# A change to a kernel

A Trainium2 kernel in raw Bass. Each change is traced through the code before it is run; then its result is given, and at the end why.

## The inputs

From the reference program:

~~~python
D_MODEL = 1024
BATCH = 1
SEQ = 512
DEPTH = 1
ROPE_THETA = 10000.0
RMS_EPS = 1e-6
NEG_INF = -1e30
MLA_HEADS = 8
MLA_Q_RANK = 256
MLA_KV_RANK = 128
MLA_NOPE_DIM = 64
MLA_ROPE_DIM = 32
MLA_V_DIM = 64
MLA_QK_DIM = MLA_NOPE_DIM + MLA_ROPE_DIM
MLA_WIDTH = MLA_HEADS * MLA_V_DIM
Q_BLOCK = 128
DIL_CONFIGS = ((128, 1), (512, 4), (2048, 16))
DIL_GROUPS = len(DIL_CONFIGS)
DIL_HEADS_PER_GROUP = 8
DIL_HEAD_DIM = 64
DIL_HEADS = DIL_GROUPS * DIL_HEADS_PER_GROUP
DIL_QKV_WIDTH = DIL_HEADS * DIL_HEAD_DIM
DIL_WIDTH = DIL_HEADS_PER_GROUP * DIL_HEAD_DIM
IN_SPLITS = (MLA_Q_RANK, MLA_KV_RANK, MLA_ROPE_DIM, MLA_WIDTH,
             DIL_QKV_WIDTH, DIL_QKV_WIDTH, DIL_QKV_WIDTH, DIL_WIDTH,
             D_MODEL, D_MODEL)
IN_WIDTH = sum(IN_SPLITS)
GRID_W = 64
MEM_TOKENS = 256
MLSTM_HEADS = 4
MLSTM_QK_DIM = 64
MLSTM_V_DIM = 128
MLSTM_CHUNK = 64
MLSTM_CONV = 5
NA_HEADS = 8
NA_HEAD_DIM = 32
NA_WIN_ROWS = 8
NA_WIN_COLS = 16
MEM_HEADS = 4
MEM_HEAD_DIM = 64
def setup_inputs(seed=0):
    out = dict(first_inputs(seed))
    for name, value in second_inputs(seed + 1).items():
        if name != "x":
            out[name + "_2"] = value
    return out
def setup_inputs(seed=0):
    import zlib
    import numpy as np
    out = dict(_drawn_inputs(seed))
    spreads = {}
    factors = {'attn_norm_g': 8.0,
     'b_gate': 8.0,
     'mla_q_norm_g': 8.0,
     'mla_kv_norm_g': 8.0,
     'conv_b_2': 30.906,
     'b_igate_2': 64.0,
     'g_na_q_2': 6.801,
     'g_na_k_2': 7.307,
     'rpb_2': 28.524,
     'g_mem_2': 6.6,
     'g_mem_q_2': 8.0,
     'g_mem_k_2': 8.0,
     'g_mlstm_2': 7.412}
    for name, (base, spread) in spreads.items():
        noise = np.random.default_rng([zlib.crc32(name.encode()), seed]).standard_normal(out[name].shape)
        drawn = base * np.exp(spread * noise) if base else spread * noise
        out[name] = __import__('jax').numpy.asarray(drawn.astype(out[name].dtype))
    for name, factor in factors.items():
        out[name] = (out[name] * factor).astype(out[name].dtype)
    return out
~~~

## The kernel

This version passes the check below. Parts that the changes do not touch are left out, as marked.

~~~python
import numpy as np
import concourse.bass as bass
from concourse import mybir
F32 = mybir.dt.float32
F32R = mybir.dt.float32r
I32 = mybir.dt.int32
ALU = mybir.AluOpType
ACT = mybir.ActivationFunctionType
AX = mybir.AxisListType
NEG = -1e30
KB = 1024
P = 128
G_QN, G_KVN, G_BG, G_MIX, G_CW, G_CB, G_ML, G_FFN, G_MEM, G_NAQ, G_NAK, G_MQ, G_MK = (
    0, 2, 3, 19, 27, 47, 51, 55, 63, 71, 72, 73, 74)
G_ROWS = 75
# ... lines 16 to 19 left out
    band = np.where(np.abs(c[None, :] - 128 - p[:, None]) <= 64, 0.0, NEG).astype(np.float32)
# ... lines 21 to 43 left out
        self.own = own
        self.met = {}
        self.n = 0
    def wait_ge(self, sem, value):
        if self.met.get(sem.name, 0) < value:
            self.met[sem.name] = value
            self.eng.wait_ge(sem, value)
    def keep(self, ins):
        self.n += 1
        ins.then_inc(self.own, 1)
        return self.n
def merge(main, n_main, side, n_side, lead=0):
    done = k = 0
    while done < min(lead, n_main):
        done += 1
        next(main, None)
    for _ in side:
        k += 1
        while done < n_main * k // n_side:
            done += 1
            next(main, None)
    for _ in main:
        pass
def drive(gen):
    for _ in gen:
        pass
def advance(gen, n):
    for _ in range(n):
# ... lines 72 to 92 left out
def program(nc, a, out):
    sems = {}
    def S(name):
        if name not in sems:
            sems[name] = nc.alloc_semaphore(name)
        return sems[name]
# ... lines 99 to 102 left out
    sp = Queue(nc.sync, S("sp_own"))
    tensor, scalar, vector, gpsimd, sync = nc.tensor, nc.scalar, nc.vector, nc.gpsimd, nc.sync
    top = [16512]
    def fixed(name, shape, dt=F32):
# ... lines 107 to 117 left out
    IDENT = fixed("IDENT", [P, P])
    BAND = fixed("BAND", [P, 384])
    BLK = fixed("BLK", [P, P])
    GT = fixed("GT", [P, G_ROWS])
# ... lines 122 to 132 left out
    def at(name, kb, shape, dt=F32):
        off = arena + int(kb * KB)
        assert off % 32 == 0
        assert off + 4 * int(np.prod(shape[1:])) <= 229344, name
        return nc.alloc_sbuf_tensor_at(name, shape, dt, offset=off)
    PS = nc.alloc_psum_tensor("PS", [P, 8, 512], F32)
    D = [0, 1, 2, 3]
    A0, A1, AT, AO = 4, 5, 6, 7
    def bank(i):
        return PS[:, i, :]
# ... lines 143 to 150 left out
    NM, DEN = sc(32), sc(32)
# ... lines 152 to 155 left out
    NM2, DEN2 = sc(48), sc(48)
    ss3, RFFN = sc(8), sc(4)
    X = at("X", 24.5, [P, 4, 1024])
# ... lines 159 to 179 left out
    E = at("E", 0, [P, 2, 512])
    ET = at("ET", 4, [P, 2, 512])
    ET2 = at("ET2", 89.5, [P, 2, 512])
    EB = [E[:, 0, :], E[:, 1, :], ET[:, 0, :], ET[:, 1, :], ET2[:, 0, :], ET2[:, 1, :]]
    ZS = at("ZS", 8, [P, 4, 512])
    OM = at("OM", 16, [P, 4, 512])
# ... lines 186 to 190 left out
    N1 = at("N1", 40.5, [P, 4, 528])
# ... lines 192 to 198 stand in the diff
    QKV = {1: qkv_set("Ga", 65.5), 2: qkv_set("Gb", 40.5), 0: qkv_set("Gc", 65.5)}
    ATH = at("ATH", 24.5, [P, 4, 512], F32R)
    ATL = at("ATL", 32.5, [P, 4, 512], F32R)
    YA = at("YA", 89.5, [P, 8, 512])
    X1 = at("X1", 24.5, [P, 4, 1024])
    TS = [at("TS0", 0, [P, 4, 512]), at("TS1", 8, [P, 4, 512])]
    DTH = at("DTH", 73, [P, 4, 512], F32R)
    DTL = at("DTL", 81, [P, 4, 512], F32R)
    MH = at("MH", 40.5, [P, 8, 512], F32R)
    ML = at("ML", 57, [P, 8, 512], F32R)
# ... lines 209 to 217 left out
    KMT = at("KMT", 16.25, [P, 2, 256])
# ... lines 219 to 225 stand in the diff
    RA = at("RA", 55, [P, 512])
    RM = at("RM", 57, [P, 512])
    RZ = at("RZ", 63, [P, 512])
    ACOL = at("ACOL", 61, [P, 4, 64])
    EMC = at("EMC", 62, [P, 4, 64])
# ... lines 231 to 240 stand in the diff
    HA = at("HA", 49, [P, 4, 512])
# ... lines 242 to 255 stand in the diff
    EML = at("EML", 61, [P, 2, 512], F32R)
# ... lines 257 to 265 left out
    def gcol(i):
        return GT[:, i:i + 1]
    def by_cols(ap):
        return ap.rearrange("p (c r) -> p r c", r=8)
    def by_rows(ap):
        return ap.rearrange("p (r c) -> p r c", r=8)
# ... lines 272 to 279 left out
    UNITS, JOB = [], {}
    mm_n = [0]
    def job(key, W, c0, ncols, nk, kind, x, form="t", nb=4, banks=D, tiles=None, keep=None, pack=None, on_pool=False):
        K = W.shape[0] // P
        us = []
# ... lines 285 to 288 left out
        JOB[key] = dict(us=us, nb=nb, banks=banks, kind=kind, x=x, form=form, keep=keep, K=K, mm=mm_n[0], tiles=tiles)
        mm_n[0] += tiles
    def extra_tiles(key, tiles):
        JOB[key] = dict(mm=mm_n[0], tiles=tiles)
# ... lines 293 to 346 left out
        n, table = 0, {}
        for key, J in JOB.items():
# ... lines 349 to 365 left out
    for key, J in JOB.items():
# ... lines 367 to 378 left out
    def weight_views(u):
        U = UNITS[u]
# ... lines 381 to 383 left out
    def raw_view(u):
        U = UNITS[u]
# ... lines 386 to 390 left out
        src = raw_view(u).rearrange("p k (h c) -> p k h c", h=8)
# ... lines 392 to 425 left out
    def flush(later):
        for _, of, i, _ in later:
            yield "end", of, i, 0
# ... lines 429 to 443 stand in the diff
        return S("turned_hi"), SPLIT[name] + f + 1
    def turned_lo(name, f):
        return S("turned_lo"), SPLIT[name] + f + 1
# ... lines 447 to 449 left out
    def attention(name, E_, ET_, lots, paired, together=0):
        LOTS[name] = dict(E=E_, ET=ET_, lots=lots, paired=paired, together=together)
        SCALED[name] = n_scaled[0]
        n_scaled[0] += len(lots) if together else 0
        BASE[name] = n_lots[0]
        n_lots[0] += len(lots)
        for i, lot in enumerate(lots):
            HEADS[name, i] = n_heads[0]
            n_heads[0] += len(lot["heads"])
    def lots_of(qt, head, groups):
        return [dict(qt=qt, heads=[head(qt, h) for h in hs], first=hs == groups[0], last=hs == groups[-1]) for hs in groups]
    def mla_head(qt, h):
# ... lines 462 to 467 stand in the diff
        def head(qt, h):
            lo, hi = (max(0, qt - 1), min(4, qt + 2)) if g == 0 else (qt, qt + 1)
# ... lines 470 to 472 left out
            return dict(q=Q[0][r, h // 2, qt * P:(qt + 1) * P], k=Q[1][r, h // 2, lo * P:hi * P],
                        w=(hi - lo) * P, mask=mask, v=[Q[2][:, t, h * 64:(h + 1) * 64] for t in range(lo, hi)],
                        nm=st[:, 512 + h:513 + h], den=st[:, 520 + h:521 + h], o=slice(h * 64, (h + 1) * 64))
# ... lines 476 to 505 stand in the diff
        by, n = COPY[name, i]
        return S(by), n
# ... lines 508 to 513 left out
    def lot_end(name, i):
        return HEADS[name, i] + len(LOTS[name]["lots"][i]["heads"])
    STORED, n_st = {}, [0, 0]
    for g in (1, 2):
        for qt in range(4):
# ... lines 519 to 526 left out
    def tensor_engine():
        held = {b: [] for b in range(8)}
# ... lines 529 to 536 left out
        def operand_ready(key, kk):
# ... lines 538 to 546 left out
            elif key == ("out", 0):
                pe.wait_ge(S("merged_lo"), kk + 1)
            elif key == ("out2", 0):
                pe.wait_ge(S("merged_lo"), 8 + kk + 1)
# ... lines 551 to 557 stand in the diff
            kind = JOB[key]["kind"]
# ... lines 559 to 616 left out
        def turn(src, nf, nt, banks, ready, reader, n0=0, of=IDENT):
            for f in range(nf):
                b = banks[f % len(banks)]
                open_bank(b)
                for sem, value in ready:
                    pe.wait_ge(sem, value)
                for t in range(nt):
                    ins = tensor.transpose(PS[:, b, t * P:(t + 1) * P], src(f, t), of[:, :])
                ins.then_inc(S("turned"), 1)
                held[b] = [(S(reader), n0 + f + 1)]
# ... lines 627 to 638 left out
        def attend(name, ready):
# ... lines 640 to 642 left out
            for what, i in attention_walk(len(A["lots"]), A["together"] or 1):
# ... lines 644 to 665 left out
                elif A["together"]:
# ... lines 667 to 671 left out
                    for y in range(len(lot["heads"])):
                        for j in range(w // P):
                            for x in range(i - n + 1, i + 1):
                                s, c = A["lots"][x]["heads"][y], y * w + j * P
                                ins = tensor.matmul(PS[s["rows"], AO, s["o"]], s["v"][j],
# ... lines 677 to 683 stand in the diff
                        open_bank(AO)
                    for n, s in enumerate(lot["heads"]):
                        for j, v in enumerate(s["v"]):
                            c = n * w + j * P
# ... lines 688 to 694 stand in the diff
        tensor.transpose(PS[:, 4, 0:8], GA[0:8, :], IDENT[0:8, 0:8]).then_inc(S("turned"), 1)
        held[4] = [(S("gta"), 1)]
# ... lines 697 to 699 left out
        tensor.transpose(PS[:, 5, 0:G_ROWS], GS[0:G_ROWS, :], IDENT[0:G_ROWS, 0:G_ROWS]).then_inc(S("turned"), 1)
        held[5] = [(S("gt"), 1)]
# ... lines 702 to 792 left out
        for kk in range(8):
# ... lines 794 to 796 left out
        held[5] = [(S("ri"), 1)]
# ... lines 798 to 854 left out
        for j in range(4):
# ... lines 856 to 859 left out
            for i in range(n):
                o = 64 * (2 * j + i)
                for f in range(2):
                    ins = tensor.transpose(PS[:, b, 256 * i + f * P:256 * i + (f + 1) * P], VF[:, f, o:o + P], IDENT[:, :])
# ... lines 864 to 893 stand in the diff
            drive(dense(("out2", n)))
        turn(lambda f, t: X1[:, t, f * P:(f + 1) * P], 8, 4, [4, 5, 6, 7, 0, 1, 2, 3], [(S("res"), RES["out2", 1] + 4)],
# ... lines 896 to 920 left out
    def scalar_engine():
# ... lines 922 to 939 left out
        def split_out(dst, src, name, f, g=1.0):
            act.wait_ge(*turned(name, f))
            scalar.activation(dst, src, ACT.Copy, scale=g).then_inc(S("turned_hi"), 1)
# ... lines 943 to 950 left out
        def tile(key, m):
# ... lines 952 to 954 left out
            if kind == "cq":
                act.wait_ge(S("xn"), 4)
                scalar.activation(CT[:, m, :], PS[:, b, 0:416], ACT.Copy).then_inc(S("ct"), 1)
# ... lines 958 to 964 stand in the diff
                rope_rows(key, m, (0, 1))
            elif kind == "v":
                if key[1] == 0:
                    act.wait_ge(S("attended"), BASE["dil", 2])
# ... lines 969 to 972 left out
            elif kind == "sig":
                if key[0] == "gm":
# ... lines 975 to 977 left out
                    dst, bias = YA[:, 4 * key[1] + m, :], gcol(G_BG + 4 * key[1] + m)
                elif key[0] == "gd":
                    act.wait_ge(S("attended"), BASE["mem"])
                    if key[1] == 1:
# ... lines 982 to 988 stand in the diff
                    if key[2] == 1 and key[1] == 1:
                        act.wait_ge(S("summed"), PLUS["pj", 1, 0] + m + 1)
# ... lines 991 to 997 stand in the diff
                for x, ready, src in ((0, "res", X1), (1, "xf", H2)):
                    act.wait_ge(S(ready), i + 1)
                    if 2 * i + x >= 2:
                        act.wait_ge(S("sq"), 2 * i + x - 1)
# ... lines 1002 to 1062 left out
        def dense(key):
            for what, u, m, k in dense_walk(key, later):
                if what == "step":
                    yield
                elif what == "take":
                    split_all(u)
                elif what == "split":
                    if u < len(UNITS) and steps[u] < 5:
                        split_step(u)
                elif what == "tile":
                    tile(u, m)
                elif what == "end":
                    end(u, m)
# ... lines 1076 to 1179 left out
                end_deferred()
# ... lines 1181 to 1187 stand in the diff
            for key in ("zd", ("gm", 0), ("gm", 1), ("om", 0), ("om", 1)):
                yield from dense(key)
        merge(first_half(), 128, attend(("dil", 0), [(S("attended"), BASE["dil", 0])]), 35, 4)
        def mixture():
# ... lines 1192 to 1195 left out
            for _ in range(6):
                yield
# ... lines 1198 to 1204 stand in the diff
        act.wait_ge(S("mem_in"), 16)
# ... lines 1206 to 1316 left out
        for f in range(4):
            act.wait_ge(*turned("qf", f))
            scalar.activation(by_cols(QF[:, f, :]), by_rows(bank([6, 7, 4, 5][f])), ACT.Copy,
                              scale=gcol(G_NAQ if f < 2 else G_NAK)).then_inc(S("qf"), 1)
        for f in range(2):
            act.wait_ge(*turned("qmf", f))
            scalar.activation(QMF[:, f, :], bank(4 + f), ACT.Copy, scale=gcol(G_MQ)).then_inc(S("qmf"), 1)
        for j in range(4):
            n = min(2, 7 - 2 * j)
            act.wait_ge(*turned("vt", j))
# ... lines 1327 to 1358 stand in the diff
        for n in range(2):
# ... lines 1360 to 1369 left out
    def vector_engine():
# ... lines 1371 to 1389 left out
        def split_out(dst, src, hi, name, f, g=1.0):
            dve.wait_ge(*turned_hi(name, f))
            vector.scalar_tensor_tensor(dst, src, g, hi.bitcast(F32), ALU.mult, ALU.subtract).then_inc(S("turned_lo"), 1)
        def head_rms(src, nh, d):
            i = n_head[0]
            n_head[0] += 1
# ... lines 1396 to 1404 stand in the diff
            dve.wait_ge(S("hrs"), i + 1)
            v = src.rearrange("p (h d) -> p h d", h=nh)
            return vector.tensor_tensor(v, v, ss.unsqueeze(2).broadcast_to([P, nh, d]), ALU.mult)
        rms = {}
        def tile(key, m):
            J = JOB[key]
# ... lines 1411 to 1417 stand in the diff
                if e < 2:
# ... lines 1419 to 1423 left out
            elif kind == "times":
                dst, of = (YA, ("gm", key[1])) if key[0] == "om" else (Y, ("gt", 0, key[2]))
# ... lines 1426 to 1432 stand in the diff
                dve.wait_ge(S("sig"), SIG[of] + m + 1)
                vector.tensor_tensor(dst[:, m, :], dst[:, m, :], bank(b), ALU.mult).then_inc(S("gated"), 1)
# ... lines 1435 to 1489 left out
        def dense(key):
            for what, u, m, k in dense_walk(key, later):
                if what == "step":
                    yield
                elif what == "take":
                    split_all(u)
                elif what == "split":
                    if u < len(UNITS) and steps[u] < 5:
                        split_step(u)
                elif what == "tile":
                    tile(u, m)
                elif what == "end":
                    end(u, m)
# ... lines 1503 to 1505 left out
        def attend(name, ready):
            A = LOTS[name]
            for sem, value in ready:
                dve.wait_ge(sem, value)
# ... lines 1510 to 1517 stand in the diff
                    ins = vector.tensor_scalar(e[:, c], e[:, c], s["den"], None, ALU.mult)
                ins.then_inc(S("scaled"), 1)
            for what, i in attention_walk(len(A["lots"]), A["together"] or 1):
# ... lines 1521 to 1523 left out
                lot, n = A["lots"][i], lot_no(name, i)
                e, et, w, qt = A["E"][i % 2], A["ET"][i % len(A["ET"])], lot["heads"][0]["w"], lot["qt"]
# ... lines 1526 to 1528 left out
                elif what == "scores":
# ... lines 1530 to 1538 stand in the diff
                            if i >= 2:
                                dve.wait_ge(S("probsT"), n - 2)
                            if name == "na":
                                dve.wait_ge(S("tb"), (1, 2, 2, 3)[qt])
# ... lines 1543 to 1550 left out
                        vector.tensor_copy(et[:, c], PS[:, AT, c]).then_inc(S("pT_dve"), 1)
                elif lot["last"] and name == "mla":
                    c = slice(qt * P, (qt + 1) * P)
                    dve.wait_ge(S("attended"), n)
                    dve.wait_ge(S("zs"), 4)
# ... lines 1556 to 1573 stand in the diff
        dve.wait_ge(*turned("ga", 0))
# ... lines 1575 to 1584 left out
        dve.wait_ge(*turned("gt", 0))
# ... lines 1586 to 1591 stand in the diff
        k = dve.keep(vector.tensor_copy(POSF[:, :], POSI[:, :]))
# ... lines 1593 to 1688 left out
                end_deferred()
# ... lines 1690 to 1696 stand in the diff
        def first_half():
# ... lines 1698 to 1702 left out
        def mixture():
# ... lines 1704 to 1727 left out
            for t in range(4):
# ... lines 1729 to 1740 left out
                dve.wait_ge(S("zs"), 4 + t + 1)
                vector.tensor_tensor(OM[:, t, :], OM[:, t, :], ZS[:, t, :], ALU.mult).then_inc(S("gdil"), 1)
                yield
# ... lines 1744 to 1750 stand in the diff
        for t in range(2):
            dve.wait_ge(S("scales"), SCALES["mem"] + t + 1)
# ... lines 1753 to 1871 left out
        def first_branch():
# ... lines 1873 to 1903 stand in the diff
            drive(dense(("out2", n)))
# ... lines 1905 to 1930 left out
    def gpsimd_engine():
# ... lines 1932 to 1989 left out
        def dense(key):
            for what, u, m, k in dense_walk(key, later):
                if what == "step":
                    yield
                elif what == "take":
                    split_all(u)
                elif what == "split":
                    if u < len(UNITS) and steps[u] < 5:
                        split_step(u)
                elif what == "tile":
                    tile(u, m)
                elif what == "end":
                    end(u, m)
# ... lines 2003 to 2124 left out
        for key in ("naqk", "nqm", "nav"):
            drive(dense(key))
        end_deferred()
        def first_branch():
# ... lines 2129 to 2138 stand in the diff
            yield from dense(("gt", 0, 1))
            for n in range(2):
                yield from dense(("pj", 0, n))
# ... lines 2142 to 2148 stand in the diff
        merge(first_branch(), 96, bias_tables(), 3, 24)
        for n in range(2):
# ... lines 2151 to 2163 left out
    def sync_engine():
# ... lines 2165 to 2190 left out
        def second_layer():
            sp.wait_ge(*mm_end(("od", 1)))
            sync.dma_start(WIF[:, :, :], w2[:, 1536:1552].rearrange("(k p) n -> p k n", p=P)).then_inc(S("if_in"), 16)
            for i, nm in enumerate(("b_igate_2", "b_fgate_2")):
                for d in range(2):
                    r = 64 * i + 32 * d
# ... lines 2197 to 2216 stand in the diff
            if u >= NRAW:
                sp.wait_ge(*rest_of(u - NRAW, UNITS[u - NRAW]["parts"] - 1))
# ... lines 2219 to 2225 left out
        sp.wait_ge(S("y_out"), 8 * 16)
    tensor_engine()
    scalar_engine()
# ... lines 2229 to 2240 stand in the diff
        arrays[f"in_{name}"] = v
# ... lines 2242 to 2246 left out
~~~

## The check

Each version is built for the chip and then run in the instruction-level simulator with its race detector on. The run must end, and the outputs must be finite and agree with the reference within bounds. A version can fail by a data race, a semaphore race, a deadlock, NaN or inf, wrong values, a read of memory that it has not written, or a refusal by the build. The simulator fills memory that was never written with NaN and refuses most reads of bytes that still belong to an earlier tile. The race detector takes semaphore waits and drains, with what follows from them, as order. Queue order serves between TensorE's matmuls and transposes, except in the row-tile case below; on another engine it does not order a compute instruction's write after an earlier compute instruction's read, whatever the distance. It also counts as data races, when nothing orders them, two engines on one PSUM bank and 32-partition quadrant, reads included; two matmuls from different row tiles of one tiling mode into one bank and quadrant; and two Pool instructions in which different Q7 cores both read or both write the same 16 partitions, the cores being counted from each operand's start partition. A wait on an engine's compute instruction covers its earlier compute instructions. Most reads of SBUF or PSUM bytes last written under another tensor's name are refused, padding included.

## Change 1, to the kernel above

~~~diff
--- before.py
+++ after.py
@@ -192,7 +192,6 @@
     N2 = at("N2", 48.75, [P, 4, 528])
     NN = [N0, N1, N2]
     maxima_dram = nc.dram_tensor("maxima_rows", [2, 4, 512], F32, kind="Internal").ap()
-    by_row = nc.dram_tensor("bias_by_row", [8, 8, 63, 8], F32, kind="Internal").ap()
     scr = [nc.dram_tensor(f"scratch{g}", [512, 528], F32, kind="Internal").ap() for g in (1, 2)]
     def qkv_set(name, kb):
         return (at(name + "q", kb, [P, 4, 512]), at(name + "k", kb + 8, [P, 4, 512]), at(name + "v", kb + 16, [P, 4, 512]))
@@ -219,7 +218,7 @@
     VM = at("VM", 18.25, [P, 2, 256])
     QMT = at("QMT", 20.25, [P, 4, 256])
     KM = at("KM", 81, [P, 2, 256])
-    SQ = at("SQ", 59, [P, 512])
+    SQ = [at("SQ0", 59, [P, 512]), at("SQ1", 93, [P, 512])]
     RI = at("RI", 49, [P, 512])
     RF = at("RF", 51, [P, 512])
     RL = at("RL", 53, [P, 512])
@@ -231,10 +230,10 @@
     CI = at("CI", 0, [P, 4, 516])
     QK = at("QK", 8.125, [P, 4, 512])
     V1 = at("V1", 40.5, [P, 4, 516])
-    OS = at("OS", 92.5, [P, 4, 512])
+    OS = at("OS", 97, [P, 4, 512])
     SG = at("SG", 87, [P, 512])
     NAQK = at("NAQK", 0, [P, 4, 512])
-    VF = at("VF", 100.5, [P, 2, 512])
+    VF = at("VF", 89, [P, 2, 512])
     MB = at("MB", 65, [P, 4, 512])
     XD = at("XD", 63, [P, 2, 2, P])
     WT = at("WT", 73, [P, 8, 512])
@@ -242,14 +241,14 @@
     QF = at("QF", 73, [P, 4, 512])
     QMF = at("QMF", 8.125, [P, 2, 512])
     SBW = [at(f"SBW{i}", 8.125 + 2 * i + (0.125 if i > 1 else 0), [P, 512]) for i in range(4)]
-    SB = [at(f"SB{i}", 8.125 + i + (0.125 if i > 3 else 0), [P, 256]) for i in range(8)]
+    SB = [at(f"SB{i}", 20.25 + 2 * i, [P, 512]) for i in range(2)]
     WINDOW = at("WINDOW", 0, [P, 3, 256])
     HMH = at("HMH", 40.5, [P, 4, 512], F32R)
     HML = at("HML", 65, [P, 4, 512], F32R)
     Y = at("Y", 89, [P, 8, 512])
-    ON = at("ON", 0, [P, 4, 256])
-    OQ = at("OQ", 4, [P, 4, 256])
-    TB = [at("TB0", 49, [P, 8, 256]), at("TB1", 81, [P, 8, 256]), at("TB2", 57, [P, 8, 256])]
+    ON = at("ON", 16.25, [P, 2, 512])
+    OQ = at("OQ", 4, [P, 2, 512])
+    TB = [at("TB0", 81, [P, 8, 256]), at("TB1", 57, [P, 8, 256]), at("TB2", 49, [P, 8, 256])]
     NTH = at("NTH", 49, [P, 2, 512], F32R)
     NTL = at("NTL", 53, [P, 2, 512], F32R)
     EMH = at("EMH", 57, [P, 2, 512], F32R)
@@ -429,15 +428,13 @@
         later.clear()
     TURN, n_turn = {}, 0
     for name, n in (("ga", 1), ("x", 8), ("gt", 1), ("ct", 3), ("kr", 1), ("dt", 4), ("mt", 8), ("h2", 8),
-                    ("rows", 1), ("kmt", 2), ("qf", 4), ("qmf", 2), ("vt", 4), ("hm", 4), ("nt", 2), ("em", 2),
-                    ("h3", 8)):
+                    ("rows", 1), ("kmt", 2), ("qf", 4), ("qmf", 2), ("vt", 4), ("hm", 4), ("h3", 8)):
         TURN[name] = n_turn
         n_turn += n
     def turned(name, f):
         return S("turned"), TURN[name] + f + 1
     SPLIT, n_split = {}, 0
-    for name, n in (("x", 8), ("ct", 3), ("dt", 4), ("mt", 8), ("h2", 8), ("hm", 4), ("nt", 2), ("em", 2),
-                    ("h3", 8)):
+    for name, n in (("x", 8), ("ct", 3), ("dt", 4), ("mt", 8), ("h2", 8), ("hm", 4), ("h3", 8)):
         SPLIT[name] = n_split
         n_split += n
     def turned_hi(name, f):
@@ -462,6 +459,7 @@
         return dict(q=MQ[0:96, h, qt * P:(qt + 1) * P], k=MK[0:96, h, :], w=512, mask=None,
                     v=[MV[:, t, h * 64:(h + 1) * 64] for t in range(4)],
                     nm=NM[:, 8 * qt + h:8 * qt + h + 1], den=DEN[:, 8 * qt + h:8 * qt + h + 1],
+                    dens=DEN[:, 8 * qt + h:8 * qt + h + 1],
                     rows=slice(64 * (h % 2), 64 * (h % 2) + 64), o=slice(h // 2 * P, h // 2 * P + P))
     def dil_head(g):
         Q = QKV[g]
@@ -476,30 +474,33 @@
         return head
     def mem_head(qt, h):
         r = slice(64 * (h % 2), 64 * (h % 2) + 64)
+        x = 32 + 4 * qt + 2 * (h % 2) + h // 2
         return dict(q=QMF[r, h // 2, qt * P:(qt + 1) * P], k=KMT[r, h // 2, :], w=256, mask=None,
                     v=[VM[:, t, 64 * h:64 * h + 64] for t in range(2)],
-                    nm=NM2[:, 32 + 4 * qt + h:33 + 4 * qt + h], den=DEN2[:, 32 + 4 * qt + h:33 + 4 * qt + h],
-                    o=slice(64 * h, 64 * h + 64))
+                    nm=NM2[:, x:x + 1], den=DEN2[:, x:x + 1], nms=NM2[:, x - h // 2:x - h // 2 + 2],
+                    dens=DEN2[:, x - h // 2:x - h // 2 + 2],
+                    rows=r, o=slice(h // 2 * P, h // 2 * P + P))
     def na_head(m, h):
         k0 = (0, 64, 192, 256)[m]
         r = slice(32 * (h % 4), 32 * (h % 4) + 32)
+        x = 8 * m + 2 * (h % 4) + h // 4
         return dict(q=QF[r, h // 4, m * P:(m + 1) * P], k=QF[r, 2 + h // 4, k0:k0 + 256], w=256,
                     mask=TB[(0, 1, 1, 2)[m]][:, h, :],
                     v=[VT[:, k0 // 64 + j, 32 * h:32 * h + 32] for j in (0, 2)],
-                    nm=NM2[:, 8 * m + h:8 * m + h + 1], den=DEN2[:, 8 * m + h:8 * m + h + 1],
-                    o=slice(32 * h, 32 * h + 32))
+                    nm=NM2[:, x:x + 1], den=DEN2[:, x:x + 1], dens=DEN2[:, x - h // 4:x - h // 4 + 2],
+                    rows=r, o=slice(h // 4 * P, h // 4 * P + P))
     def every_qt(head, groups):
         return [lot for qt in range(4) for lot in lots_of(qt, head, groups)]
     attention("mla", EB[0:2], EB[2:6], every_qt(mla_head, [[h] for h in range(8)]), False, 2)
     for g in (1, 2):
         attention(("dil", g), EB[0:2], EB[2:4], every_qt(dil_head(g), [[0, 2, 4, 6], [1, 3, 5, 7]]), True)
     attention(("dil", 0), EB[0:2], EB[2:4], every_qt(dil_head(0), [[h] for h in range(8)]), True)
-    attention("mem", SB[4:6], SB[6:8], every_qt(mem_head, [[h] for h in range(4)]), True)
-    attention("na", SBW[0:2], SBW[2:4], every_qt(na_head, [[0, 4], [1, 5], [2, 6], [3, 7]]), True)
+    attention("mem", SBW[2:4], SB, every_qt(mem_head, [[0, 2], [1, 3]]), True, 2)
+    attention("na", SBW[0:2], SBW[2:4] + SB, every_qt(na_head, [[0, 4], [1, 5], [2, 6], [3, 7]]), True, 4)
     COPY, n_copy = {}, {"pT_act": 0, "pT_dve": 0}
     for name, A in LOTS.items():
         for i in range(len(A["lots"])):
-            by = "pT_act" if i % 2 else "pT_dve"
+            by = "pT_act" if i % 2 or name == "mem" else "pT_dve"
             n_copy[by] += 1
             COPY[name, i] = (by, n_copy[by])
     def copied(name, i):
@@ -551,7 +552,7 @@
             elif key == "kvm":
                 pe.wait_ge(*turned_lo("mt", kk))
             elif kind == "plus":
-                pe.wait_ge(*turned_lo("nt" if key[1] == 1 else "em", kk))
+                pe.wait_ge(S("nt_lo" if key[1] == 1 else "em_lo"), kk + 1)
             elif kind == "up":
                 pe.wait_ge(*turned_lo("h3", kk))
         def released(key, m):
@@ -677,7 +678,7 @@
                                                     A["ET"][x % len(A["ET"])][:, c:c + P], start=j == 0, stop=j == w // P - 1)
                     ins.then_inc(S("attended"), n)
                     if lot["last"]:
-                        held[AO] = [(S("om"), lot["qt"] + 1)]
+                        held[AO] = [(S({"mla": "om", "mem": "oq", "na": "on"}[name]), lot["qt"] + 1)]
                 else:
                     pe.wait_ge(*copied(name, i))
                     if lot["first"]:
@@ -688,7 +689,7 @@
                             ins = tensor.matmul(PS[:, AO, s["o"]], et[:, c:c + P], v, start=j == 0, stop=j == len(s["v"]) - 1)
                     ins.then_inc(S("attended"), 1)
                     if lot["last"]:
-                        held[AO] = [(S({("dil", 0): "n0", "mem": "oq", "na": "on"}.get(name, "staged")),
+                        held[AO] = [(S({("dil", 0): "n0"}.get(name, "staged")),
                                      lot["qt"] + 1 + (4 if name == ("dil", 2) else 0))]
         pe.wait_ge(S("ident_in"), 16)
         pe.wait_ge(S("ga_in"), 16)
@@ -864,30 +865,19 @@
             ins.then_inc(S("turned"), 1)
             held[b] = [(S("vt"), j + 1)]
         def first_branch():
-            g = dense(("gt", 0, 0))
-            for t in range(4):
-                for _ in range(4):
-                    next(g)
-                    yield
-            for f in range(4):
-                turn(lambda _, t: HA[:, t, f * P:(f + 1) * P], 1, 4, [AT], [(S("hg"), 4)], "turned_lo", SPLIT["hm"] + f)
-                next(g)
-                yield
-            yield from g
+            yield from dense(("gt", 0, 0))
+            turn(lambda f, t: HA[:, t, f * P:(f + 1) * P], 4, 4, D, [(S("hg"), 4)], "turned_lo", SPLIT["hm"])
             yield from dense(("gt", 0, 1))
             for n in range(2):
                 yield from dense(("pj", 0, n))
         def both_attentions():
             yield from attend("mem", [(S("qmf"), 2), (S("kmt"), 2)])
             yield from attend("na", [(S("qf"), 4), (S("vt"), 4)])
-        merge(first_branch(), 96, both_attentions(), 38, 4)
+        merge(first_branch(), 96, both_attentions(), 30, 4)
         for n in range(2):
             for j in (1, 2):
                 end_deferred()
                 drive(dense(("gt", j, n)))
-                if n == 0 and j == 1:
-                    turn(lambda f, t: ON[:, t, f * P:(f + 1) * P], 2, 4, [4, 5], [(S("on"), 4)], "turned_lo", SPLIT["nt"])
-                    turn(lambda f, t: OQ[:, t, f * P:(f + 1) * P], 2, 4, [6, 7], [(S("oq"), 4)], "turned_lo", SPLIT["em"])
                 drive(dense(("pj", j, n)))
         end_deferred()
         for n in range(2):
@@ -958,7 +948,10 @@
             elif kind == "z":
                 if key == "zd":
                     act.wait_ge(S("om"), 4)
-                scalar.activation(ZS[:, m, :], bank(b), ACT.Sigmoid).then_inc(S("z_sig"), 1)
+                if key == "zd":
+                    scalar.activation(ZS[:, m, :], bank(b), ACT.Tanh, scale=0.5).then_inc(S("z_sig"), 1)
+                else:
+                    scalar.activation(ZS[:, m, :], bank(b), ACT.Sigmoid).then_inc(S("z_sig"), 1)
             elif kind == "rope":
                 e = ROPE[key] + m
                 act.wait_ge(S("rope_c"), e + 1)
@@ -982,7 +975,8 @@
                         act.wait_ge(S("gdil"), 4)
                     dst, bias = TS[key[1]][:, m, :], gcol(G_BG + 8 + 4 * key[1] + m)
                 elif key[1] == 0:
-                    act.wait_ge(S("hg"), 4)
+                    act.wait_ge(S("hg"), 4 * key[2])
+                    act.wait_ge(S("hsq"), 14)
                     dst, bias = Y[:, 4 * key[2] + m, :], 0.0
                 else:
                     act.wait_ge(S("attended"), n_lots[0])
@@ -991,7 +985,10 @@
                     elif key[2] == 1:
                         act.wait_ge(S("merged_lo"), PLUS_END["pj", 2, 0] + m + 1)
                     dst, bias = TSb[key[1] - 1][:, m, :], 0.0
-                scalar.activation(dst, bank(b), ACT.Sigmoid, bias=bias).then_inc(S("sig"), 1)
+                if key[0] == "gm" or key[0:2] == ("gt", 0):
+                    scalar.activation(dst, bank(b), ACT.Tanh, scale=0.5, bias=bias).then_inc(S("sig"), 1)
+                else:
+                    scalar.activation(dst, bank(b), ACT.Sigmoid, bias=bias).then_inc(S("sig"), 1)
             elif kind == "res" and key[0] == "out":
                 n, c = key[1], slice(512 * key[1], 512 * key[1] + 512)
                 i = RES[key] + m
@@ -1181,7 +1178,7 @@
         merge(qkv(1), 96, attend("mla", [mm_end("ukv")]), 38, 12)
         act.wait_ge(S("om"), 4)
         for f in range(4):
-            scalar.activation(ATH[:, f, :], OM[:, f, :], ACT.Copy).then_inc(S("at_hi"), 1)
+            scalar.activation(ATH[:, f, :], OM[:, f, :], ACT.Copy, scale=0.5).then_inc(S("at_hi"), 1)
         merge(qkv(2), 96, attend(("dil", 1), [(S("attended"), BASE["dil", 1])]), 11, 4)
         merge(qkv(0), 96, attend(("dil", 2), [(S("attended"), BASE["dil", 2])]), 11, 4)
         def first_half():
@@ -1198,7 +1195,7 @@
         merge(dense(("gd", 0)), 32, mixture(), 6)
         drive(dense(("gd", 1)))
         for f in range(4):
-            split_out(DTH[:, f, :], bank(4 + f), "dt", f)
+            split_out(DTH[:, f, :], bank(4 + f), "dt", f, 0.5)
         drive(dense(("od", 0)))
         drive(dense(("od", 1)))
         end_deferred()
@@ -1327,32 +1324,26 @@
             scalar.activation(VT[:, 2 * j:2 * j + n, :], PS[:, (6, 7)[j % 2], 0:256 * n].rearrange("p (i c) -> p i c", i=n),
                               ACT.Copy).then_inc(S("vt"), 1)
         def first_branch():
-            g = dense(("gt", 0, 0))
-            for t in range(4):
-                for _ in range(4):
-                    next(g)
-                    yield
+            yield from dense(("gt", 0, 0))
             for f in range(4):
-                split_out(HMH[:, f, :], bank(AT), "hm", f, gcol(G_ML + f))
-                next(g)
-                yield
-            yield from g
+                split_out(HMH[:, f, :], bank(D[f]), "hm", f, gcol(G_ML + f))
             yield from dense(("gt", 0, 1))
             for n in range(2):
                 yield from dense(("pj", 0, n))
         def both_attentions():
             yield from attend("mem", [])
             yield from attend("na", [(S("attended"), BASE["na"])])
-        merge(first_branch(), 96, both_attentions(), 38, 4)
+        merge(first_branch(), 96, both_attentions(), 30, 4)
+        act.wait_ge(S("on"), 4)
+        act.wait_ge(S("oq"), 4)
+        for f in range(2):
+            scalar.activation(by_rows(NTH[:, f, :]), by_cols(ON[:, f, :]), ACT.Copy).then_inc(S("nt_hi"), 1)
+        for f in range(2):
+            scalar.activation(EMH[:, f, :], OQ[:, f, :], ACT.Copy).then_inc(S("em_hi"), 1)
         for n in range(2):
             for j in (1, 2):
                 end_deferred()
                 drive(dense(("gt", j, n)))
-                if n == 0 and j == 1:
-                    for f in range(2):
-                        split_out(by_rows(NTH[:, f, :]), by_cols(bank(4 + f)), "nt", f)
-                    for f in range(2):
-                        split_out(EMH[:, f, :], bank(6 + f), "em", f)
                 drive(dense(("pj", j, n)))
         end_deferred()
         act.wait_ge(S("merged_lo"), 16)
@@ -1396,9 +1387,10 @@
             ss = HN[:, 16 * (i % 4):16 * (i % 4) + nh]
             if i:
                 dve.wait_ge(S("hsq"), i)
-            k = dve.keep(vector.tensor_tensor(SQ[:, 0:nh * d], src, src, ALU.mult))
+            sq = SQ[i > 1]
+            k = dve.keep(vector.tensor_tensor(sq[:, 0:nh * d], src, src, ALU.mult))
             dve.wait_ge(dve.own, k)
-            vector.tensor_reduce(ss, SQ[:, 0:nh * d].rearrange("p (h d) -> p h d", h=nh), AX.X, ALU.add).then_inc(
+            vector.tensor_reduce(ss, sq[:, 0:nh * d].rearrange("p (h d) -> p h d", h=nh), AX.X, ALU.add).then_inc(
                 S("hsq"), 1)
             return ss, i
         def head_scale(src, nh, d, ss, i):
@@ -1411,7 +1403,11 @@
             kind, b = J["kind"], J["banks"][m]
             if kind == "z":
                 dve.wait_ge(S("z_sig"), Z[key] + m + 1)
-                vector.tensor_tensor(ZS[:, m, :], ZS[:, m, :], bank(b), ALU.mult).then_inc(S("zs"), 1)
+                if key == "zd":
+                    vector.scalar_tensor_tensor(ZS[:, m, :], ZS[:, m, :], 1.0, bank(b), ALU.add, ALU.mult).then_inc(
+                        S("zs"), 1)
+                else:
+                    vector.tensor_tensor(ZS[:, m, :], ZS[:, m, :], bank(b), ALU.mult).then_inc(S("zs"), 1)
             elif kind == "rope":
                 e = ROPE[key] + m
                 dve.wait_ge(*mm(key, m))
@@ -1426,7 +1422,8 @@
                 n = key[-1]
                 dve.wait_ge(*mm(key, m))
                 dve.wait_ge(S("sig"), SIG[of] + m + 1)
-                vector.tensor_tensor(dst[:, 4 * n + m, :], dst[:, 4 * n + m, :], bank(b), ALU.mult).then_inc(S("times"), 1)
+                vector.scalar_tensor_tensor(dst[:, 4 * n + m, :], dst[:, 4 * n + m, :], 1.0, bank(b), ALU.add,
+                                            ALU.mult).then_inc(S("times"), 1)
             elif kind == "plus":
                 dst, of = (TS[key[1]], ("gd", key[1])) if key[0] == "od" else (TSb[key[1] - 1], ("gt", key[1], key[2]))
                 dve.wait_ge(*mm(key, m))
@@ -1510,8 +1507,8 @@
             def scale(i):
                 e, w = A["E"][i % 2], A["lots"][i]["heads"][0]["w"]
                 dve.wait_ge(S("probs"), lot_end(name, i))
-                for j, s in enumerate(A["lots"][i]["heads"]):
-                    k = dve.keep(vector.reciprocal(s["den"], s["den"]))
+                dens = A["lots"][i]["heads"][0]["dens"]
+                k = dve.keep(vector.reciprocal(dens, dens))
                 for j, s in enumerate(A["lots"][i]["heads"]):
                     c = slice(j * w, (j + 1) * w)
                     dve.wait_ge(dve.own, k)
@@ -1530,9 +1527,14 @@
                     dve.wait_ge(S("scores"), n)
                     if name in (("dil", 1), ("dil", 2)) and slot_stored_before(name[1], qt):
                         dve.wait_ge(*slot_stored_before(name[1], qt))
+                    if name == "mem":
+                        vector.tensor_reduce(lot["heads"][0]["nms"], PS[:, (A0, A1)[i % 2], :].rearrange(
+                            "p (h c) -> p h c", h=2), AX.X, ALU.max, negate=True).then_inc(S("negmax"), 2)
                     for j, s in enumerate(lot["heads"]):
                         c = slice(j * w, (j + 1) * w)
                         ps = PS[:, (A0, A1)[i % 2], c]
+                        if name == "mem":
+                            continue
                         if s["mask"] is None:
                             vector.tensor_reduce(s["nm"], ps, AX.X, ALU.max, negate=True).then_inc(S("negmax"), 1)
                         else:
@@ -1556,18 +1558,10 @@
                     vector.tensor_tensor(OM[:, :, c], PS[:, AO, :].rearrange("p (f q) -> p f q", f=4), ZS[:, :, c],
                                          ALU.mult).then_inc(S("om"), 1)
                 elif lot["last"] and name in ("mem", "na"):
-                    den, dst, d, done = {"mem": (DEN2[:, 32 + 4 * qt:36 + 4 * qt], OQ, 64, "oq"),
-                                         "na": (DEN2[:, 8 * qt:8 * qt + 8], ON, 32, "on")}[name]
-                    nh = den.shape[1]
-                    dve.wait_ge(S("probs"), lot_end(name, i))
-                    k = dve.keep(vector.reciprocal(den, den))
-                    dve.wait_ge(dve.own, k)
+                    dst, done = (OQ, "oq") if name == "mem" else (ON, "on")
                     dve.wait_ge(S("attended"), n)
-                    if name == "na":
-                        dve.wait_ge(S("tb"), 3)
-                    vector.tensor_tensor(dst[:, qt, :].rearrange("p (h d) -> p h d", h=nh),
-                                         PS[:, AO, 0:nh * d].rearrange("p (h d) -> p h d", h=nh),
-                                         den.unsqueeze(2).broadcast_to([P, nh, d]), ALU.mult).then_inc(S(done), 1)
+                    vector.tensor_copy(dst[:, :, qt * P:(qt + 1) * P],
+                                       PS[:, AO, 0:256].rearrange("p (f q) -> p f q", f=2)).then_inc(S(done), 1)
                 elif lot["last"] and name != ("dil", 0):
                     dve.wait_ge(S("attended"), n)
                     vector.tensor_copy(STG[:, qt % 2, 0:512], bank(AO)).then_inc(S("staged"), 1)
@@ -1586,6 +1580,8 @@
         vector.tensor_copy(GT[:, 0:G_ROWS], PS[:, 5, 0:G_ROWS]).then_inc(S("gt"), 1)
         dve.wait_ge(S("gt"), 1)
         vector.tensor_scalar(GT[:, G_NAQ:G_NAQ + 1], GT[:, G_NAQ:G_NAQ + 1], 32 ** -0.5, None, ALU.mult)
+        vector.tensor_scalar(GT[:, G_BG:G_BG + 8], GT[:, G_BG:G_BG + 8], 0.5, None, ALU.mult)
+        vector.tensor_scalar(GT[:, G_ML:G_ML + 4], GT[:, G_ML:G_ML + 4], 0.5, None, ALU.mult)
         vector.tensor_scalar(GT[:, G_MQ:G_MQ + 1], GT[:, G_MQ:G_MQ + 1], 64 ** -0.5, None, ALU.mult).then_inc(S("gt"), 1)
         dve.wait_ge(S("pos_in"), 16)
         dve.wait_ge(S("cc_in"), 16)
@@ -1690,7 +1686,8 @@
         merge(qkv(1), 96, attend("mla", [mm_end("ukv")]), 38, 12)
         for f in range(4):
             dve.wait_ge(S("at_hi"), f + 1)
-            vector.tensor_tensor(ATL[:, f, :], OM[:, f, :], ATH[:, f, :].bitcast(F32), ALU.subtract).then_inc(S("at_lo"), 1)
+            vector.scalar_tensor_tensor(ATL[:, f, :], OM[:, f, :], 0.5, ATH[:, f, :].bitcast(F32), ALU.mult,
+                                        ALU.subtract).then_inc(S("at_lo"), 1)
         dve.wait_ge(S("masks_in"), 32)
         merge(qkv(2), 96, attend(("dil", 1), [(S("attended"), BASE["dil", 1])]), 11, 4)
         merge(qkv(0), 96, attend(("dil", 2), [(S("attended"), BASE["dil", 2])]), 11, 4)
@@ -1744,7 +1741,7 @@
         merge(dense(("gd", 0)), 32, mixture(), 6)
         drive(dense(("gd", 1)))
         for f in range(4):
-            split_out(DTL[:, f, :], bank(4 + f), DTH[:, f, :], "dt", f)
+            split_out(DTL[:, f, :], bank(4 + f), DTH[:, f, :], "dt", f, 0.5)
         drive(dense(("od", 0)))
         drive(dense(("od", 1)))
         end_deferred()
@@ -1873,31 +1870,35 @@
             g = dense(("gt", 0, 0))
             dve.wait_ge(S("ha"), 16)
             for t in range(4):
-                head_scale(HA[:, t, :], 4, 128, *head_rms(HA[:, t, :], 4, 128)).then_inc(S("han"), 1)
-                for _ in range(4):
+                sums = head_rms(HA[:, t, :], 4, 128)
+                for _ in range(3):
                     next(g)
                     yield
+                head_scale(HA[:, t, :], 4, 128, *sums).then_inc(S("han"), 1)
+                for _ in range(3):
+                    next(g)
+                    yield
+            yield from g
             for f in range(4):
-                split_out(HML[:, f, :], bank(AT), HMH[:, f, :], "hm", f, gcol(G_ML + f))
-                next(g)
-                yield
-            yield from g
+                split_out(HML[:, f, :], bank(D[f]), HMH[:, f, :], "hm", f, gcol(G_ML + f))
             yield from dense(("gt", 0, 1))
             for n in range(2):
                 yield from dense(("pj", 0, n))
         def both_attentions():
             yield from attend("mem", [(S("qf"), 4), (S("qmf"), 2)])
             yield from attend("na", [(S("attended"), BASE["na"])])
-        merge(first_branch(), 96, both_attentions(), 38, 4)
+        merge(first_branch(), 96, both_attentions(), 30, 4)
+        for f in range(2):
+            dve.wait_ge(S("nt_hi"), f + 1)
+            vector.tensor_tensor(by_rows(NTL[:, f, :]), by_cols(ON[:, f, :]), by_rows(NTH[:, f, :]).bitcast(F32),
+                                 ALU.subtract).then_inc(S("nt_lo"), 1)
+        for f in range(2):
+            dve.wait_ge(S("em_hi"), f + 1)
+            vector.tensor_tensor(EML[:, f, :], OQ[:, f, :], EMH[:, f, :].bitcast(F32), ALU.subtract).then_inc(S("em_lo"), 1)
         for n in range(2):
             for j in (1, 2):
                 end_deferred()
                 drive(dense(("gt", j, n)))
-                if n == 0 and j == 1:
-                    for f in range(2):
-                        split_out(by_rows(NTL[:, f, :]), by_cols(bank(4 + f)), by_rows(NTH[:, f, :]), "nt", f)
-                    for f in range(2):
-                        split_out(EML[:, f, :], bank(6 + f), EMH[:, f, :], "em", f)
                 drive(dense(("pj", j, n)))
         end_deferred()
         for n in range(2):
@@ -2129,10 +2130,13 @@
             g = dense(("gt", 0, 0))
             for t in range(4):
                 head_rstd(10 + t, 4, 128)
+                for _ in range(3):
+                    next(g)
+                    yield
                 pool.wait_ge(S("han"), t + 1)
                 pool.wait_ge(S("os"), t + 1)
                 gpsimd.tensor_tensor(HA[:, t, :], HA[:, t, :], OS[:, t, :], ALU.mult).then_inc(S("hg"), 1)
-                for _ in range(4):
+                for _ in range(3):
                     next(g)
                     yield
             yield from g
@@ -2142,7 +2146,7 @@
         def bias_tables():
             pool.wait_ge(S("window_in"), 16)
             for t in range(3):
-                pool.wait_ge(S(f"table_in{t}"), 256)
+                pool.wait_ge(S(f"table_in{t}"), 16)
                 gpsimd.tensor_tensor(TB[t][:, :, :], TB[t][:, :, :],
                                      WINDOW[:, t, :].unsqueeze(1).broadcast_to([P, 8, 256]), ALU.add).then_inc(S("tb"), 1)
                 yield
@@ -2197,20 +2201,20 @@
                     sync.dma_start(IFB[r:r + 4, :], a[nm][0, d, :].rearrange("(h o) -> h o", o=1)).then_inc(S("ifb_in"), 16)
             sync.dma_start(TRIF[:, :], a["k_trif"]).then_inc(S("masks_in"), 16)
             sync.dma_start(TRIB[:, :], a["k_trib"]).then_inc(S("masks_in"), 16)
-        def relative():
-            for r in range(8):
-                sync.dma_start(by_row[r], a["rpb_2"][:, :, 7 - r:15 - r]).then_inc(S("by_row"), 16)
-        def tables():
-            sp.wait_ge(S("by_row"), 8 * 16)
+        def table(t):
+            sync.dma_start(TB[t][:, :, :].rearrange("p h c -> p (h c)"), a["rpb_2"][t]).then_inc(S(f"table_in{t}"), 16)
+        def first_tables():
+            sp.wait_ge(S("ha"), 16)
+            table(0)
+            sp.wait_ge(*turned("qf", 3))
+            sync.dma_start(WINDOW[:, :, :].rearrange("p t c -> p (t c)"), a["k_window"]).then_inc(S("window_in"), 16)
+            table(1)
+        def last_table():
             sp.wait_ge(*turned("hm", 3))
-            sync.dma_start(WINDOW[:, :, :].rearrange("p t c -> p (t c)"), a["k_window"]).then_inc(S("window_in"), 16)
-            for t, off in ((0, 31), (1, 23), (2, 15)):
-                for q in range(16):
-                    sync.dma_start(TB[t][8 * q:8 * q + 8, :, :],
-                                   by_row[:, :, off - q:off - q + 32, :].rearrange("r h x i -> r h (x i)")).then_inc(
-                                       S(f"table_in{t}"), 16)
-        before = {1: gains, 6: band, JOB["gd", 1]["us"][0]: residual, JOB["out", 1]["us"][0]: final_gain, JOB["out", 1]["us"][1]: memory,
-                  JOB["kvm"]["us"][0]: second_layer, JOB["pj", 0, 0]["us"][0]: tables, 8: relative}
+            table(2)
+        before = {1: gains, 6: band, JOB["gd", 1]["us"][0]: residual, JOB["out", 1]["us"][0]: memory, JOB["out", 1]["us"][1]: final_gain,
+                  JOB["kvm"]["us"][0]: second_layer, JOB["gt", 0, 1]["us"][1]: first_tables,
+                  JOB["pj", 0, 1]["us"][0]: last_table}
         for u, U in enumerate(UNITS):
             if u in before:
                 before[u]()
@@ -2229,12 +2233,18 @@
     vector_engine()
     gpsimd_engine()
     sync_engine()
+def bias_layout(rpb):
+    rows = np.pad(rpb.transpose(0, 2, 1), ((0, 0), (16, 16), (0, 0)))
+    q, r = np.divmod(np.arange(128), 8)
+    x = np.array([31, 23, 15])[:, None, None] - q[:, None] + np.arange(32)
+    i = 7 - r[:, None] + np.arange(8)
+    return rows[:, x[:, :, :, None], i[None, :, None, :]].transpose(1, 2, 0, 3, 4).reshape(3, 128, 2048)
 def kernel(**inputs):
     import concourse.bacc as bacc
     from concourse.bass_utils import run_bass_kernel_spmd
     nc = bacc.Bacc("TRN2", target_bir_lowering=False, num_devices=1)
     every = {**{k: np.asarray(v) for k, v in inputs.items()}, **constants()}
-    every["rpb_2"] = np.pad(every["rpb_2"][0].transpose(0, 2, 1), ((0, 0), (16, 16), (0, 0)))
+    every["rpb_2"] = bias_layout(every["rpb_2"][0])
     arrays, aps = {}, {}
     for name, v in every.items():
         v = np.ascontiguousarray(v)
~~~

### Trace

1. The hunks in order.
 - `by_row` DRAM goes. `SQ` becomes two buffers at 59 and 93 KB (2 KB each).
 - `OS` moves 92.5→97 (8 KB), `VF` 100.5→89 (4 KB).
 - `SB` becomes two [P,512] at 20.25 and 22.25. `ON` moves to 16.25 (4 KB), `OQ` stays at 4 with a new shape; the `TB` order is 81, 57, 49.
 - Turn and split names "nt" and "em" go.
 - `dens` comes for mla, mem and na heads, `nms` for mem, and `rows` and `o` change for mem and na; mem and na become `together` walks.
 - mem copies all go to ACT.
 - TensorE: `nt_lo`/`em_lo` waits, `held[AO]` names, "hm" turns in D banks, merge count 30.
 - Sigmoid becomes Tanh(0.5x) for zd, gm and gt 0, with 0.5 factors.
 - DVE: `scale` uses one reciprocal; mem gets one maximum; the tail copies.
 - Pool: merged loop, table wait 16.
 - SP: `table`, `first_tables`, `last_table`; memory and final_gain swap units. Host: `bias_layout`.

2. Tanh algebra. sigmoid(x+b) = 0.5(1+tanh(0.5x+0.5b)). `G_BG:G_BG+8` is halved, which are the gm columns (`G_BG + 4*key[1] + m`, 0..7); gd uses +8.. and keeps Sigmoid. zd: ZS = (tanh+1)·z, twice the value; at_hi reads OM with scale 0.5, ATL uses 0.5·OM − hi. But zd concerns the dilated branch while at_hi reads the mla OM. Which z key feeds mla?

3. `act.wait_ge(S("om"), 4)` precedes zd's ZS write, so mla used the earlier z, which takes the Sigmoid arm. The mla product then has factor 1. The 0.5 on ATH therefore pairs with gm: YA = (tanh+1)·om projection, twice the value, and the projection input is halved. DTH 0.5 pairs with zd. gt 0: Y = (tanh+1)·pj, paired with G_ML halved, through `gcol(G_ML + f)` in both HMH and HML. All three pair.

4. GT writes on DVE: three scalings of disjoint columns, then the last increments `gt` to 2. Each reads and writes its own columns after `gt` 1. A wait on the last covers the earlier ones. G_ML columns 51..54 and G_BG 3..10 do not overlap G_NAQ 71. Closed.

5. `split_out` on DVE: out = src·g − hi with g=0.5 or a column. ACT's Copy with scale 0.5 matches. `dt` passes g as the sixth positional on DVE `(dst, src, hi, name, f, g)` and the fifth-plus-one on ACT `(dst, src, name, f, g)`. Closed.

6. mem heads. Lots [0,2],[1,3], per qt two lots; `together` 2. In a lot both heads share parity h%2, so rows r are the same, and o = h//2·P gives columns 0:128 and 128:256. x = 32+4qt+2(h%2)+h//2: lot 0 gives x=32,33, lot 1 gives 34,35. `nms = x-h//2 : +2` from heads[0] (h=0 or 1, h//2=0) is two columns. `negmax` +2 for two heads; the reduce over [P,2,256] of the bank yields [P,2]. A semaphore reaching n+2 at once satisfies waits n+1 and n+2. Highest index is 47 of `sc(48)`. Closed.

7. na heads: lots [0,4],...; x = 8m+2(h%4)+h//4: pairs adjacent, max 31. rows 32(h%4), o by h//4. `together` 4 needs four ET buffers: SBW[2:4]+SB is four, with `i % 4`. The matmul `PS[s["rows"], AO, s["o"]], s["v"][j], ET[...]` outputs 32 partitions by 128: stationary v [128 keys, 32], moving ET. The loop goes y, j, x with `start=j==0` per x: each x has its own column tile and quadrant. For mem rows are 64 wide, quadrant pairs. Groups y=0 and y=1 share bank and quadrant, but y=0 finishes before y=1 starts, so clearing bits does no harm. Row tile is full 128 for all (keys on 128 partitions). Closed.

8. Result layout: AO[rows, f·128+q] with partition = 32(h%4)+d and f = h//4, giving feature 128f + partition = 32h+d. Correct for na. For mem, partition 64(h%2)+d, f=h//2, feature 64h+d. Correct. So ON[:, f, tokens] is already transposed, as the plus matmul needs.

9. `scale`: waits `probs` lot_end, reciprocal of `dens`, waits own, multiplies e, increments `scaled`. For mla dens is one column. E buffers `i%2`: mem SBW[2:4], na SBW[0:2]. mem ET is SB. na ET includes SBW[2:4], written by pT copies while mem's E may still be read by TensorE transposes: na's first lots run after mem's `attended`, given by na's `ready` (`BASE["na"]`). SB in na x=2,3 after mem's AV likewise. Closed.

10. mem copies all by ACT: `COPY` counts pT_act for every mem lot. Who does the copying? The DVE and ACT branches in the `attend` functions are in left-out lines (1543 to 1550 on DVE; the ACT loop). The condition there would have to know about "mem". The printed last line is `vector.tensor_copy(et[:, c], PS[:, AT, c]).then_inc(S("pT_dve"), 1)`, its guard unseen but probably `copied(name, i)`-like. The guard must follow COPY for consistency; the lines are left out, so nothing is decided.

11. Memory map, in KB offsets. SBW at 8.125, 10.125, 12.375, 14.375, so SBW3 ends 16.375. ON starts 16.25 to 20.25. Does SBW[3] (14.375..16.375) overlap ON?

12. i=3: 8.125+6+0.125 = 14.25; i=2: 12.25. SBW3 ends 16.25, so step 11 misadded. ON 16.25..20.25 overlaps KMT (16.25..18.25) and VM (18.25..20.25); both are read only by mem. The ON write needs na `attended`, after mem. QMT 20.25..24.25 overlaps SB 20.25..24.25: QMT is [P,4,256], a source of the qmf transposes; SB written after. `QMF` 8.125..12.125 overlaps SBW0/1, na's E, first written after mem attended via scores. mem E at 12.25..16.25 is clear of QMF. Closed.

13. OQ at 4..8 and WINDOW (0..3) lie over NAQK (0..8). WINDOW is DMAed after `turned("qf",3)`, and NAQK[:, t, :] sources qf; VF at 89 is separate. WINDOW 0..3 and OQ 4..8 disjoint. NAQK reads by qf and any head_rms on DVE precede qf. Closed.

14. TB0 at 81..89, DMAed after only `S("ha") 16`. Who else lives at 81..89? KM at 81..83, SG at 87..89, WT 73..89 and QF 73..81. KM is scaled and turned for kmt; its turn order against `ha`, and WT/SG use, is left out. TB1 57..65 after qf: it overlaps SQ0 (59..61), used by i ≤ 1, and EMC/ACOL/RM at 57..65; XD 63..65. The swap of SQ to SQ1 at 93..95 for i>1 is the deliberate guard. SQ1 versus Y at 89..105: Y's ACT write waits `hsq` 14, all head_rms reductions (10 + 4).

15. Y[:, 0:4] spans 89..97, OS sits at 97..105. Write of Y[:, 4n..] for n=1 waits `hg` 4, so OS reads are done. VF 89..93 read by `vt`; ACT evacuated vt itself, so those turns are complete. SQ1 93..95 against VF 89..93: disjoint. HA (49..57) and OS stand clear of both.

16. Could the `hsq` 14 wait deadlock? ACT's gt(0,0) tile 0 waits hsq 14; DVE emits head_rms t=0..3 with three `next(g)` steps between. DVE's gt(0,0) generator needs `times`-like work? "gt" is sig kind on ACT; DVE's dense takes splits of weights. Reduction t=3 comes after 18 steps of g on DVE and within 21 of the 24 or so taken. head_rms waits `hsq` i and `dve.own`; head_scale waits `hrs` from Pool, whose loop does head_rstd(10+t) then three steps then `han`. Pool's head_rstd t+1 waits for DVE sums t+1, issued after han t. No cycle. The DVE side of the attention merged in also waits for TensorE scores only. gt(0,0) splits feeding TensorE happen in order; tile 0 on ACT comes after TensorE has its whole K loop (32 steps). ACT's deferred wait sits at a tile, near step 32, and the weight splits before it are already issued. Closed.

17. ACT `hg` 4·key[2]: for n=0 that is `hg` 0. The "hm" turn uses D banks 0..3 after gt(0,0), whose held entries are ACT sig reads; `open_bank` covers. Reader `turned_lo` opens them for gt(0,1).

18. TB2 at 49..57 overlaps HA (49..57), DMAed after `turned("hm",3)`; the hm turns are the last readers of HA. NTH/NTL 49..57 and EMH 57..61, EML 61..65 are written after `on` 4. na reads TB1 and TB2 for its mask on DVE, whose results precede `on` 4. Pool's TB adds precede `tb` 3, waited by m=3. NTH by ACT after `on`: ordered. `last_table` at unit pj(0,1) is needed by `tb` and na qt=3 inside the merge: it waits for `turned("hm", 3)`, not for na. `tb` per qt (1,2,2,3) fits.

19. `nt_hi` f+1 is waited by DVE, `nt_lo` f+1 by TensorE; n=1's reuse has the same values. NTL needs ON, EML needs OQ; both written by DVE itself: ON RAW on DVE is covered through ACT's `on` 4 wait followed by `nt_hi`. Closed.

20. bias_layout: transposed rpb padded to (8,63,15); x is (3,128,32), i (128,8). Index shapes give (8,3,128,32,8), transpose(1,2,0,3,4) gives (3,128,8,32,8). Max x = 62, max i = 14. It equals the old `by_row[r][..., off-q+.., 7-r+i]`, p=8q+r. Each DMA is +16; Pool waits 16. Closed.

21. Weighing. The riskiest new access is the TB0 DMA into 81..89 after `ha` 16 alone, with the old users KM and SG; the `ha` DMA itself sits behind the mLSTM output, which SG precedes, and Y's write over SQ1 closes by `hsq` 14. The unseen copy guard for mem also stays open. Nothing printed fails, so a pass is the forecast, with a data race as the main remainder.

Verdict before the run: it passes the check (chance of passing: 66 in 100).

### Result

The version passed the check. It also gave the right result on a Trainium2 chip.

## Why change 1 passed

A near version deadlocked:

~~~text
DeadlockException: Deadlock detected!
simulate(): machine quiescent with 12 timeline(s) still parked — deadlock:
  Core 0: ACT waits for PL, PL waits for DVE, DVE waits for ACT.
  Core 0: ACT is stuck at I-9096 (Activation, kernel.py:988): hg (Sem178) is 3 and must be >= 4. PL I-12812 (TensorTensor, kernel.py:2137) would add 1, but comes 1 instruction after I-12811, where PL is stuck.
  Core 0: PL is stuck at I-12811 (EventSemaphore, just before kernel.py:2137): han (Sem249) is 3 and must be >= 4. DVE I-11605 (TensorTensor, kernel.py:1398) would add 1, but comes 1 instruction after I-11603, where DVE is stuck.
[cut]
~~~

From that version to this one:

~~~diff
--- before.py
+++ after.py
@@ -219,5 +219,5 @@
     QMT = at("QMT", 20.25, [P, 4, 256])
     KM = at("KM", 81, [P, 2, 256])
-    SQ = [at("SQ0", 59, [P, 512]), at("SQ1", 89.5, [P, 512])]
+    SQ = [at("SQ0", 59, [P, 512]), at("SQ1", 93, [P, 512])]
     RI = at("RI", 49, [P, 512])
     RF = at("RF", 51, [P, 512])
@@ -231,8 +231,8 @@
     QK = at("QK", 8.125, [P, 4, 512])
     V1 = at("V1", 40.5, [P, 4, 516])
-    OS = at("OS", 92.5, [P, 4, 512])
+    OS = at("OS", 97, [P, 4, 512])
     SG = at("SG", 87, [P, 512])
     NAQK = at("NAQK", 0, [P, 4, 512])
-    VF = at("VF", 100.5, [P, 2, 512])
+    VF = at("VF", 89, [P, 2, 512])
     MB = at("MB", 65, [P, 4, 512])
     XD = at("XD", 63, [P, 2, 2, P])
@@ -976,5 +976,6 @@
                     dst, bias = TS[key[1]][:, m, :], gcol(G_BG + 8 + 4 * key[1] + m)
                 elif key[1] == 0:
-                    act.wait_ge(S("hg"), 4)
+                    act.wait_ge(S("hg"), 4 * key[2])
+                    act.wait_ge(S("hsq"), 14)
                     dst, bias = Y[:, 4 * key[2] + m, :], 0.0
                 else:
@@ -2146,5 +2147,5 @@
             pool.wait_ge(S("window_in"), 16)
             for t in range(3):
-                pool.wait_ge(S("table_in"), 16 * (t + 1))
+                pool.wait_ge(S(f"table_in{t}"), 16)
                 gpsimd.tensor_tensor(TB[t][:, :, :], TB[t][:, :, :],
                                      WINDOW[:, t, :].unsqueeze(1).broadcast_to([P, 8, 256]), ALU.add).then_inc(S("tb"), 1)
@@ -2202,5 +2203,5 @@
             sync.dma_start(TRIB[:, :], a["k_trib"]).then_inc(S("masks_in"), 16)
         def table(t):
-            sync.dma_start(TB[t][:, :, :].rearrange("p h c -> p (h c)"), a["rpb_2"][t]).then_inc(S("table_in"), 16)
+            sync.dma_start(TB[t][:, :, :].rearrange("p h c -> p (h c)"), a["rpb_2"][t]).then_inc(S(f"table_in{t}"), 16)
         def first_tables():
             sp.wait_ge(S("ha"), 16)
~~~

The fragile place is ACT's write of `Y[:, 4 * key[2] + m, :]` for the `gt` 0 tiles, over memory that DVE and Pool still use.

In the near version `OS` lay at 92.5 to 100.5 KB. The first half of `Y` (89 to 97) overlapped it, so `act.wait_ge(S("hg"), 4)` protected Pool's reads of `OS`. The message shows the price: ACT holds at `hg` 3 of 4, Pool before its last product at `han` 3 of 4, DVE just before the `head_scale` that adds it, and DVE waits for ACT. DVE's own awaited semaphore is cut; likely it is work merged or queued before that `head_scale`, which ACT would supply after its tile.

Here `OS` is at 97 to 105, clear of the first half. `act.wait_ge(S("hg"), 4 * key[2])` asks 0 for the first half and 4 only for the second, which covers `OS`. `SQ1` at 93 to 95 still lies under the first half, so `act.wait_ge(S("hsq"), 14)` waits for all 10 + 4 reductions. The fourth is issued three steps before the last `head_scale`; the near version's DVE, stuck one instruction before that `head_scale`, was already past it, so this wait can be met where `hg` 4 could not. The deciding rule is in the code and message: a wait must not need an increment queued behind work that waits for a later output of the waiting engine.

The trace in hindsight. The forecast was right. Steps 15 and 16 decided it: `hg` 4 only for the second half of `Y`, and `hsq` 14 reached before the last `head_scale`.

Step 16 is false in "also waits for TensorE scores only": DVE's `scale` waits `probs`, and the near message has DVE waiting for ACT. Its "with three `next(g)` steps between" is false too: six stand between two `head_rms` calls, three on each side of `head_scale`. Step 5 is false in "fifth-plus-one on ACT": `g` is the fifth argument there. Step 11's "14.375..16.375" is false, 14.25 to 16.25, as step 12 corrects. Step 14's "EMC/ACOL/RM at 57..65" is false: they end at 63.

Steps 10 and 14 rested on left-out lines; the pass settles the mem copy guard and, for the simulator's schedule, the `TB0` load. Step 16's place for ACT's tile, "near step 32", rests on an unprinted `dense_walk`, and the near message speaks against it: ACT is held at a `gt` 0 tile while DVE, about 21 steps in, waits for work that ACT has still to do.

To carry over. When a buffer move leaves one engine's output over another's input, trace each wait guarding that output back through every engine to see whether its increment is queued behind work that waits for a later output of the waiting engine; a wait per half, or on the earlier reader, can break such a cycle.
